# A change to a kernel

A Trainium2 kernel in raw Bass. Each change is traced through the code before it is run; then its result is given, and at the end why.

## The inputs

From the reference program:

~~~python
D_MODEL = 1024
BATCH = 1
SEQ = 512
DEPTH = 1
D_MIX = D_MODEL
EPS = 1e-6
ROPE_THETA = 10000.0
MLA_HEADS = 8
MLA_QK_NOPE = 64
MLA_QK_ROPE = 32
MLA_QK_DIM = MLA_QK_NOPE + MLA_QK_ROPE
MLA_V_DIM = 64
MLA_Q_RANK = 256
MLA_KV_RANK = 128
MLA_WIDTH = MLA_HEADS * MLA_V_DIM
ATTN_BLOCK = 128
RET_HEADS = 8
RET_HEAD_DIM = 64
RET_WIDTH = RET_HEADS * RET_HEAD_DIM
RET_CHUNK = 128
IN_SPLITS = (
    MLA_Q_RANK,
    MLA_KV_RANK,
    MLA_QK_ROPE,
    RET_WIDTH, RET_WIDTH, RET_WIDTH, RET_WIDTH,
)
IN_COLS = sum(IN_SPLITS)
PEER_HEADS = 8
PEER_N_KEYS = 128
PEER_N_EXPERTS = PEER_N_KEYS * PEER_N_KEYS
PEER_KEY_DIM = 256
PEER_HALF = PEER_KEY_DIM // 2
PEER_TOPK = 16
PEER_TOKEN_BLOCK = 128
DEPTH_2 = 2
N_MIXERS = 4
NORM_EPS = 1e-6
HEAD_DIM = 64
NEG_INF = -1e30
POOL_WINDOWS = (2, 4, 8, 16)
POOL_GROUP = D_MODEL // len(POOL_WINDOWS)
DIFF_HEADS = D_MODEL // (2 * HEAD_DIM)
DIFF_SUBLN_EPS = 1e-5
Q_BLOCK = 128
LRU_WIDTH = D_MODEL
LRU_BLOCKS = D_MODEL // HEAD_DIM
def setup_inputs(seed=0):
    out = dict(first_inputs(seed))
    for name, value in second_inputs(seed + 1).items():
        if name != "x":
            out[name + "_2"] = value
    return out
def setup_inputs(seed=0):
    import zlib
    import numpy as np
    out = dict(_drawn_inputs(seed))
    spreads = {}
    factors = {'g_q_norm': 8.0,
     'g_kv_norm': 3.652,
     'g_ret_norm': 11.146,
     'diff_lam_q1_2': 3.364,
     'ffn_conv_b_2': 4.471,
     'g_norm2': 4.142,
     'diff_lam_k2_2': 2.808}
    for name, (base, spread) in spreads.items():
        noise = np.random.default_rng([zlib.crc32(name.encode()), seed]).standard_normal(out[name].shape)
        drawn = base * np.exp(spread * noise) if base else spread * noise
        out[name] = jnp.asarray(drawn.astype(out[name].dtype))
    for name, factor in factors.items():
        out[name] = (out[name] * factor).astype(out[name].dtype)
    return out
~~~

## The kernel

This version passes the check below. Parts that the changes do not touch are left out, as marked.

~~~python
from contextlib import ExitStack
import numpy as np
import concourse.bass as bass
from concourse import mybir
F32 = mybir.dt.float32
F32R = mybir.dt.float32r
I32 = mybir.dt.int32
U32 = mybir.dt.uint32
ACT = mybir.ActivationFunctionType
ALU = mybir.AluOpType
AX = mybir.AxisListType.X
P = 128
D, T = 1024, 512
KT, TT = D // P, T // P
EPS = 1e-6
ROPE_THETA = 10000.0
MLA_H, NOPE, ROPE, MLA_V, Q_RANK = 8, 64, 32, 64, 256
MLA_QK = NOPE + ROPE
# ... lines 19 to 25 left out
FT = D_FF // P
WINDOWS = (2, 4, 8, 16)
# ... lines 28 to 33 left out
PEER_STEPS = N_EXP // 256
C_V = C_PEER + PEER_STEPS
C_POOL = C_V + PEER_STEPS
# ... lines 37 to 48 left out
ONES, IDENT, SWAP64, SWAP96, BLOCKMEAN, CAUSAL, IOTA = range(7)
NTAB = 7
# ... lines 51 to 57 left out
class Chain:
    def __init__(self, eng, sem):
        self.eng, self.sem, self.n = eng, sem, 0
    def __call__(self, ins):
        ins.then_inc(self.sem, 1)
        self.n = self.n + 1
        self.eng.wait_ge(self.sem, self.n)
def build(nc, A, O):
    out = O.get("out")
    with ExitStack() as ctx:
        def sb(name, shape, dt=F32, scope=ctx):
            return scope.enter_context(nc.sbuf_tensor("sb_" + name, shape, dt))
        def sem(name):
            return ctx.enter_context(nc.semaphore(name))
        def sems(stage, *names):
            return {n: sem(stage + "_" + n) for n in names}
        xT = sb("xT", [P, KT, T])
        hH = sb("hH", [P, KT, T], F32R)
        hL = sb("hL", [P, KT, T], F32R)
# ... lines 77 to 80 left out
        tab = sb("tab", [P, NTAB, P])
        mod = sb("mod", [P, 48])
        gain1 = sb("gain1", [P, KT])
        gain2 = sb("gain2", [P, KT])
        small = sb("small", [P, 16])
        scr = sb("scr", [P, 9, T])
        posi = sb("posi", [P, T], I32)
# ... lines 88 to 91 left out
        ps = ctx.enter_context(nc.psum_tensor("ps", [P, 8, T], F32))
        def col(name, i=0, n=1):
            o, m = VEC[name]
            assert i + n <= m
            return vec[:, o + i:o + i + n]
# ... lines 97 to 102 left out
        with ExitStack() as s2:
# ... lines 104 to 106 left out
            rope_r = sb("rope_r", [P, 2, T], scope=s2)
# ... lines 108 to 144 left out
        oneJ, oneI = [[scr[:, 4 * q + i, :].rearrange("p (t n) -> p t n", t=4) for i in range(4)] for q in range(2)]
        wa = [scr[:, m, :] for m in range(2)]
        gin = [scr[:, 2 + 2 * i:4 + 2 * i, :] for i in range(2)]
        PAD = 8
# ... lines 149 to 155 stand in the diff
            dv = sb("dv", [P, TT, D], scope=s9)
            rope_d = sb("rope_d", [P, 2, T], scope=s9)
        with ExitStack() as s10:
            gcv = [sb(f"gcv{i}", [P, T], scope=s10) for i in range(2)]
# ... lines 160 to 165 left out
        ld_const = sem("ld_const")
        ld_x = sem("ld_x")
        ld_ada = [sem(f"ld_ada{i}") for i in range(4)]
        ld_stage = [sem(f"ld_stage{i}") for i in range(STAGES)]
        w_hi = sem("w_hi")
        w_split = sem("w_split")
        w_begun = sem("w_begun")
        s_ada = sems("ada", "silu", "exp", "summed", "cols", "mod")
        s_norm = sems("norm", "sq", "sum", "rec", "root", "xr", "t", "hi", "lo")
# ... lines 175 to 182 left out
        def n_at(name, what):
            at = 0
            for n, tiles, split in NORMS:
                if n == name:
                    return at
                if what in ("rec", "root"):
                    at += 1
                elif what == "xr":
                    at += 0 if n in NORM_GAIN else tiles
# ... lines 192 to 200 stand in the diff
        s_rn = sems("retn", "mean", "cent", "sq", "var", "rec", "root", "gexp", "yn", "hi", "lo")
        s_mr = sems("mrope", "proj", "copied", "perm", "roped", "kr")
        s_mk = sems("mkv", "k", "kcopied", "v", "vcopied")
        s_ma = sems("mla", "scores", "negmax", "exp", "probs", "trans", "pt", "o", "hi", "lo")
        s_wo1 = sems("wout", "proj", "added")
        s_q = sems("query", "keys", "proj", "copied", "scores", "scopied", "top", "negbest", "gexp", "chosen",
                   "trans", "tcopied")
# ... lines 208 to 215 stand in the diff
        s_da = sems("diff", "lam", "scores", "negmax", "exp", "probs", "trans", "at", "o")
# ... lines 217 to 223 stand in the diff
            n = src.shape[-1]
            if k >= STAGES:
                sp.wait_ge(w_split, c - (STAGES - 1))
# ... lines 227 to 229 left out
        def split_hi(act, k, n=CHUNK, i=0, per=0):
# ... lines 231 to 233 left out
            act.activation(wH[k % SLOTS][:, 0:n], stage[k % STAGES][:, 0:n], ACT.Copy).then_inc(w_hi, 1)
        def split_lo(dve, k, n=CHUNK, i=0, per=0):
            dve.wait_ge(w_hi, k + 1 + i * per)
            dve.tensor_tensor(wL[k % SLOTS][:, 0:n], stage[k % STAGES][:, 0:n], wH[k % SLOTS][:, 0:n],
                              ALU.subtract).then_inc(w_split, 1)
# ... lines 239 to 252 left out
        def split_hi_at(act, k):
            if k < C_END:
                split_hi(act, k, chunk_len(k))
        def split_lo_at(dve, k):
            if k < C_END:
                split_lo(dve, k, chunk_len(k))
        def three(pe, dst, lh, ll, rh, rl, first, last, begins=False):
# ... lines 260 to 264 left out
        def product(pe, k, dst, cols, nkt, width, rH, rL, done, begins, arriving=None):
            wh = wH[k % SLOTS][:, 0:nkt * width].rearrange("p (k n) -> p k n", k=nkt)
            wl = wL[k % SLOTS][:, 0:nkt * width].rearrange("p (k n) -> p k n", k=nkt)
            for q in range(nkt):
                if arriving:
                    pe.wait_ge(*arriving(q))
                m = three(pe, dst, wh[:, q, cols], wl[:, q, cols], rH[:, q, :], rL[:, q, :], q == 0, q == nkt - 1,
                          begins and q == 0)
# ... lines 273 to 298 stand in the diff
            return [scr[:, 4 * q:4 * q + 4, :].rearrange("p b (k a) -> p (b k) a", a=TOPK) for q in range(2)]
        block = ctx.enter_context(nc.Block())
        @block.sync
        def _(sp):
            sp.dma_start(vec[:, :], A["vectors"]).then_inc(ld_const, 16)
            sp.dma_start(posi[:, :], A["positions_l"][:, 0:T].broadcast_to([P, T])).then_inc(ld_const, 16)
            sp.dma_start(lams[:, :, :].rearrange("p a b -> p (a b)"),
                         A["lams"].broadcast_to([P, 4 * HD])).then_inc(ld_const, 16)
            sp.dma_start(tab[:, :, :], A["tables"]).then_inc(ld_const, 16)
            for k in range(KT):
                if k == 4:
                    sp.dma_start(xT[:, :, :], A["x_l"]).then_inc(ld_x, 16)
                if k >= 4:
                    sp.wait_ge(s_ada["summed"], k - 3)
                sp.dma_start(ada[k % 4][:, :], A["w_ada_l"][k]).then_inc(ld_ada[k % 4], 16)
# ... lines 314 to 319 left out
            for r in range(16):
                if r < 2:
                    sp.wait_ge(w_split, C_UQ + r + 1)
                else:
                    sp.wait_ge(s_ada["summed"], KT + 2 * (r - 1))
                sp.dma_start(stage[r % 2][:, :], A["w_ada_l"][KT + r]).then_inc(ld_ada[r % 2], 16)
# ... lines 326 to 332 stand in the diff
            sp.wait_ge(s_wo1["added"], KT)
            sp.dma_start(keysT[:, :, :], A["keys_l"]).then_inc(s_q["keys"], 16)
            for k in range(2, 8):
                load(sp, C_QUERY + k, A["w_query_l"][k])
            for s in range(2):
                load(sp, C_PEER + s, A["u_l"][s])
# ... lines 339 to 346 left out
            for par in range(2):
                sp.dma_start(wg[par][:, :, :, :], wd_i[:, :, 4 * par:4 * par + 4, :]).then_inc(s_e[f"wg{par}"], 16)
# ... lines 349 to 355 left out
            def spread_load(s0, i=0):
                par = (s0 // 2) % 2
                sp.wait_ge(s_e["wa"], 2 * (s0 - 2) + 8 * i)
                sp.dma_start(wg[par][:, :, :, :], wd_i[:, :, bass.ds(2 * s0 + 8 * i, 4), :]
                             ).then_inc(s_e[f"wg{par}"], 16)
# ... lines 361 to 367 left out
            with sp.Fori(0, PEER_STEPS // 4 - 1) as i:
                for q in range(4):
                    load(sp, C_V + 3 + q + 4 * i, A["v_l"][4 * i + q + 3], C_V + 3 + q)
                    gate_load(2 + q, i)
                    if q % 2 == 1:
                        spread_load(3 + q, i)
            gate_load(PEER_STEPS - 2)
# ... lines 375 to 381 stand in the diff
                load(sp, c + 1, A["up_l"][l, 1])
                load(sp, c + 2, A["down_l"][l, 0])
                with sp.Fori(0, FT // 2 - 1) as i:
                    for q in range(2):
                        load(sp, c + 3 + 2 * q + 4 * i, A["up_l"][l, 2 * i + q + 2], c + 3 + 2 * q)
                        load(sp, c + 4 + 2 * q + 4 * i, A["down_l"][l, 2 * i + q + 1], c + 4 + 2 * q)
                load(sp, c + 2 * FT - 1, A["down_l"][l, FT - 1])
# ... lines 389 to 394 left out
            for k in range(KT):
                sp.wait_ge(s_norm["t"], n_at("final2", "t") + k + 1)
                sp.dma_start(out[:, k, :], xT[:, k, :]).then_inc(stored, 16)
            sp.wait_ge(stored, 16 * KT)
        @block.scalar
        def _(act):
            def norm(name, src, nkt, gains=None, shifts=None, dstH=None, dstL=None, ready=None, mod_at=None):
                s = s_norm
                for k in range(nkt):
                    if ready:
                        act.wait_ge(ready[0], ready[1] + k + 1)
                    if k >= 2:
                        act.wait_ge(s["sum"], n_at(name, "sum") + k - 1)
                    act.activation(scr[:, k % 2, :], src(k), ACT.Square).then_inc(s["sq"], 1)
                act.wait_ge(s["rec"], n_at(name, "rec") + 1)
                act.activation(scr[:, 3, :], scr[:, 4, :], ACT.Sqrt).then_inc(s["root"], 1)
                if mod_at:
                    act.wait_ge(s_ada["mod"], mod_at)
                if name in NORM_GAIN:
                    for k in range(nkt if dstH is not None else 0):
                        act.wait_ge(s["t"], n_at(name, "t") + k + 1)
                        act.activation(dstH[:, k, :], norm_out(k), ACT.Copy).then_inc(s["hi"], 1)
                    return
                for k in range(nkt):
                    act.wait_ge(s["xr"], n_at(name, "xr") + k + 1)
                    if k >= 2:
                        act.wait_ge(s["lo"], n_at(name, "lo") + k - 1)
                    d = scr[:, 7 + k % 2, :]
                    act.activation(d, scr[:, k % 2, :], ACT.Identity, scale=gains(k),
# ... lines 424 to 433 stand in the diff
            norm("norm1", lambda k: xT[:, k, :], KT, lambda k: gain1[:, k:k + 1], lambda k: mod[:, k:k + 1],
                 dstH=hH, dstL=hL, mod_at=2)
            split_hi_at(act, 0)
            split_hi_at(act, 1)
            def load_decay(h):
                if h >= 2:
                    act.wait_ge(s_rt["decayed"], TT * (h - 1))
                act.dma_start(decay[h % 2][:, :], A["decays"][h]).then_inc(s_rt[f"ld{h % 2}"], 16)
# ... lines 442 to 448 stand in the diff
                n = P if t < 3 else MLA_QK
                act.wait_ge(s_lat["proj"], t + 1)
                act.activation(lat[0:n, t, :], ps[0:n, t % 2, :], ACT.Copy).then_inc(s_lat["copied"], 1)
            for t in range(8):
                if t % 2 == 0:
                    split_hi_at(act, C_RQK + t // 2 + 2)
                act.wait_ge(s_rr["proj"], t + 1)
                act.activation(qk[:, t, :], ps[:, t % 2, :], ACT.Copy).then_inc(s_rr["copied"], 1)
# ... lines 457 to 459 left out
            for t in range(4):
                if t % 2 == 0:
                    split_hi_at(act, C_RG + t // 2 + 2)
                act.wait_ge(s_rp["proj"], t + 1)
# ... lines 464 to 470 left out
            for m in range(4):
# ... lines 472 to 475 left out
                act.activation(qk[:, m, :], ps[:, 4 + m % 2, :], ACT.Copy).then_inc(s_rt["ycopied"], 1)
            for b in range(2):
                act.wait_ge(s_rn["cent"], b + 1)
                act.activation(qk[:, 4 + 2 * b:6 + 2 * b, :], qk[:, 2 * b:2 * b + 2, :], ACT.Square
                               ).then_inc(s_rn["sq"], 1)
            for b in range(2):
                act.wait_ge(s_rn["rec"], b + 1)
                act.activation(qk[:, 4 + 2 * b:6 + 2 * b, :], qk[:, 4 + 2 * b:6 + 2 * b, :], ACT.Sqrt
                               ).then_inc(s_rn["root"], 1)
            for b in range(2):
                act.wait_ge(s_rn["yn"], b + 1)
                act.activation(hH[:, 4 + 2 * b:6 + 2 * b, :], qk[:, 2 * b:2 * b + 2, :], ACT.Copy
                               ).then_inc(s_rn["hi"], 1)
            act.wait_ge(s_rn["lo"], 2)
# ... lines 490 to 496 stand in the diff
            split_hi_at(act, C_OUT)
            for h in range(MLA_H):
                act.wait_ge(s_mk["k"], h + 1)
                act.activation(kh[0:NOPE, h, :], ps[0:NOPE, h % 2, :], ACT.Copy).then_inc(s_mk["kcopied"], 1)
            split_hi_at(act, C_OUT + 1)
            def mla_pt(u):
# ... lines 503 to 506 left out
                act.activation(scr[:, 2:2 + qt + 1, qt * P:(qt + 1) * P],
                               ps[:, 2 + u % 2, 0:(qt + 1) * P].rearrange("p (k n) -> p k n", n=P),
                               ACT.Copy).then_inc(s_ma["pt"], 1)
# ... lines 510 to 514 left out
            for u in range(MLA_H * TT):
# ... lines 516 to 519 left out
                act.activation(scr[:, u % 2, 0:n], ps[:, u % 2, 0:n], ACT.Exp, bias=stats[:, 1, u:u + 1],
                               scale=MLA_QK ** -0.5, accum_out=stats[:, 2, u:u + 1]).then_inc(s_ma["exp"], 1)
# ... lines 522 to 528 left out
            norm("norm2", lambda k: xT[:, k, :], KT, lambda k: gain2[:, k:k + 1], lambda k: mod[:, 24 + k:25 + k],
                 dstH=hH, dstL=hL,
                 ready=(s_wo1["added"], 0), mod_at=4)
# ... lines 532 to 601 left out
            def peer_act(s0, i=0, has_split=True):
                if has_split:
                    split_hi(act, C_V + s0 + 2, CHUNK, i, 4)
                for m in range(2):
                    act.wait_ge(s_e["wa"], 2 * s0 + m + 1 + 8 * i)
                    if s0 >= 2:
                        act.wait_ge(s_e["o"], s0 - 1 + 4 * i)
                    act.activation(waH[s0 % 2][m][:, :], wa[m], ACT.Copy).then_inc(s_e["hi"], 1)
            peer_act(0)
            peer_act(1)
            with act.Fori(0, PEER_STEPS // 4 - 1) as i:
                for q in range(4):
# ... lines 614 to 631 stand in the diff
                    k = c + 2 * s0 + 1 + q
                    split_hi(act, k, CHUNK if is_up(k - c) else D, i, 4)
                if not has_a:
                    return
# ... lines 636 to 642 left out
                act.activation(faH[s0 % 2][:, :], fa[s0 % 2][:, :], ACT.Copy).then_inc(s["hi"], 1)
# ... lines 644 to 652 left out
            norm("ffn0", lambda k: xT[:, k, :], KT, dstH=hH, dstL=hL,
                 ready=(s_p["added"], 0))
            ffn_scalar(0, C_FFN1)
            split_hi_at(act, C_QKV)
# ... lines 657 to 663 stand in the diff
                act.wait_ge(s_dr["proj"], t + 1)
                act.activation(dqk[:, t, :], ps[:, t % 2, :], ACT.Copy).then_inc(s_dr["copied"], 1)
            for k in range(4):
                split_hi_at(act, C_QKV + 8 + k + 2)
            act.wait_ge(s_da["lam"], 1)
            act.activation(small[:, 2:4], small[:, 0:2], ACT.Exp).then_inc(s_da["lam"], 1)
            def diff_at(u):
# ... lines 671 to 674 left out
                act.activation(scr[:, 5:9, qt * P:(qt + 1) * P],
                               ps[:, 4 + u % 2, :].rearrange("p (k n) -> p k n", n=P),
                               ACT.Copy).then_inc(s_da["at"], 1)
# ... lines 678 to 707 left out
            norm("ffn1", lambda k: xT[:, k, :], KT, dstH=hH, dstL=hL,
                 ready=(s_wo2["added"], 0))
            ffn_scalar(1, C_FFN2)
            norm("final2", lambda k: xT[:, k, :], KT,
                 ready=(s_f[1]["added"], KT * (FT - 1)))
        @block.vector
        def _(dve):
# ... lines 715 to 727 left out
            def norm(name, src, nkt, dst=None, dstL=None, dstH=None, rooted=False):
                s = s_norm
                if not rooted:
                    norm_root(name, nkt)
                if name in NORM_GAIN:
                    for k in range(nkt):
                        if dst is None and k >= 4:
                            dve.wait_ge(s["lo"], n_at(name, "lo") + k - 3)
                        dve.scalar_tensor_tensor(norm_out(k) if dst is None else dst(k), src(k),
                                                 col(NORM_GAIN[name], k), scr[:, 6, :], ALU.mult,
                                                 ALU.mult).then_inc(s["t"], 1)
                    return
                def low(k):
                    dve.wait_ge(s["hi"], n_at(name, "hi") + k + 1)
                    dve.tensor_tensor(dstL[:, k, :], scr[:, 7 + k % 2, :], dstH[:, k, :],
                                      ALU.subtract).then_inc(s["lo"], 1)
                for k in range(nkt):
                    if k >= 2:
                        dve.wait_ge(s["t"], n_at(name, "t") + k - 1)
                    dve.tensor_tensor(scr[:, k % 2, :], src(k), scr[:, 6, :], ALU.mult).then_inc(s["xr"], 1)
                    if dst is None and k >= 1:
# ... lines 749 to 755 stand in the diff
                mid = float((np.float32(mid).view(np.uint32) & np.uint32(0xFFFFF000)).view(np.float32))
                lo = float(np.float32(two_pi - hi - mid))
                ang, turn = scr[:, 5, :], scr[:, 6, :]
                chain(dve.tensor_copy(ang, positions))
                chain(dve.tensor_scalar(ang, ang, inv, None, ALU.mult))
                for q in range(2):
                    chain(dve.tensor_scalar(turn, ang, 1.0 / two_pi, 0.25 if q == 0 else 0.0, ALU.mult, ALU.add))
                    chain(dve.tensor_scalar(turn, turn, 12582912.0, None, ALU.add))
                    chain(dve.tensor_scalar(turn, turn, -12582912.0, None, ALU.add))
                    chain(dve.scalar_tensor_tensor(tabs(q), turn, -hi, ang, ALU.mult, ALU.add))
                    chain(dve.scalar_tensor_tensor(tabs(q), turn, -mid, tabs(q), ALU.mult, ALU.add))
# ... lines 767 to 774 stand in the diff
                chain(dve.tensor_tensor(tmp, swapped, tabs(1)[0:n], ALU.mult))
                chain(dve.tensor_tensor(x, x, tabs(0)[0:n], ALU.mult))
                dve.tensor_tensor(x, x, tmp, ALU.add).then_inc(done, 1)
# ... lines 778 to 781 left out
            dve.tensor_tensor(sc[:, :], sc1[:, :], col("c", 0, 8), ALU.mult).then_inc(s_ada["silu"], 1)
# ... lines 783 to 795 left out
            dve.tensor_tensor(mod[:, 0:16], ps[:, 0, 0:16], col("b_ada", 0, 16), ALU.add).then_inc(s_ada["mod"], 1)
            dve.wait_ge(s_ada["mod"], 1)
            def gain(g, scale, name):
                chain(dve.tensor_scalar(g[:, :], scale, 1.0, None, ALU.add))
                dve.tensor_tensor(g[:, :], g[:, :], col(name, 0, 8), ALU.mult).then_inc(s_ada["mod"], 1)
            gain(gain1, mod[:, 8:16], "g_norm1")
            norm("norm1", lambda k: xT[:, k, :], KT, dstL=hL, dstH=hH, rooted=True)
# ... lines 803 to 809 stand in the diff
                if t % 2 == 0:
                    split_lo_at(dve, C_RQK + t // 2 + 2)
                dve.wait_ge(s_rr["perm"], t + 1)
                rope(qk[:, t, :], ps[:, 2 + t % 2, :], lambda q: rope_r[:, q, :], P, s_rr["roped"])
                dve.wait_ge(s_rr["roped"], t + 1)
            norm("normq", lambda k: lat[:, k, :], 2, dst=lambda k: lat[:, k, :])
# ... lines 816 to 818 left out
            for j in range(8):
                c, tt = j // TT, j % TT
                dve.wait_ge(s_rp["proj"], 4 + j + 1)
# ... lines 822 to 859 left out
            for b in range(2):
                y = qk[:, 2 * b:2 * b + 2, :]
                dve.wait_ge(s_rn["mean"], 2 * b + 2)
                dve.tensor_tensor(y, y, ps[:, 6 * b:6 * b + 2, :], ALU.subtract).then_inc(s_rn["cent"], 1)
            for b in range(2):
                dve.wait_ge(s_rn["var"], 2 * b + 2)
                chain(dve.tensor_scalar(rv[:, 2 * b:2 * b + 2, :], ps[:, 4 - 2 * b:6 - 2 * b, :], EPS, None, ALU.add))
                dve.reciprocal(qk[:, 4 + 2 * b:6 + 2 * b, :], rv[:, 2 * b:2 * b + 2, :]).then_inc(s_rn["rec"], 1)
            for b in range(2):
                var, root = rv[:, 2 * b:2 * b + 2, :], qk[:, 4 + 2 * b:6 + 2 * b, :]
                tmp = scr[:, 1 + 2 * b:3 + 2 * b, :]
                dve.wait_ge(s_rn["root"], b + 1)
                chain(dve.tensor_tensor(tmp, var, root, ALU.mult))
                chain(dve.scalar_tensor_tensor(tmp, tmp, -0.5, root, ALU.mult, ALU.mult))
                chain(dve.scalar_tensor_tensor(tmp, tmp, 1.5, root, ALU.add, ALU.mult))
                chain(dve.tensor_tensor(tmp, tmp, scr[:, 5 + 2 * b:7 + 2 * b, :], ALU.mult))
                for m in (2 * b, 2 * b + 1):
# ... lines 877 to 883 stand in the diff
            dve.wait_ge(s_mr["kr"], 1)
            for h in range(MLA_H):
                dve.tensor_copy(kh[NOPE:MLA_QK, h, :], lat[NOPE:MLA_QK, 3, :]).then_inc(s_mr["kr"], 1)
# ... lines 887 to 906 left out
                dve.tensor_tensor(hL[:, m, :], ps[:, 4 + m % 2, :], hH[:, m, :], ALU.subtract).then_inc(s_ma["lo"], 1)
# ... lines 908 to 1037 left out
            def peer_dve(s0, i=0, has_split=True):
# ... lines 1039 to 1042 left out
                dve.wait_ge(s_e[f"ga{s0 % 2}"], 16 * (s0 // 2 + 1) + 32 * i)
                for m in range(2):
                    if s0 >= 1:
                        dve.wait_ge(s_e["lo"], 2 * s0 + m - 1 + 8 * i)
                    dve.tensor_tensor(wa[m].rearrange("p (b t) -> p b t", b=NTB),
                                      gin[s0 % 2][:, m, :].rearrange("p (b t) -> p b t", b=NTB),
                                      wg[par][:, :, 2 * (s0 % 2) + m, :], ALU.mult).then_inc(s_e["wa"], 1)
                for m in range(2):
                    dve.wait_ge(s_e["hi"], 2 * s0 + m + 1 + 8 * i)
                    dve.tensor_tensor(waL[s0 % 2][m][:, :], wa[m], waH[s0 % 2][m][:, :],
                                      ALU.subtract).then_inc(s_e["lo"], 1)
            peer_dve(0)
            peer_dve(1)
            with dve.Fori(0, PEER_STEPS // 4 - 1) as i:
                for q in range(4):
# ... lines 1058 to 1077 stand in the diff
                                         ALU.mult, ALU.add).then_inc(s_p["added"], 1)
            dve.wait_ge(s_p["added"], KT)
            def ffn_dve(l, c, s0, i=0, has_a=True, splits=2, has_o=True):
                s = s_f[l]
                def add(d):
                    dve.wait_ge(s["o"], KT * (s0 - 1) + d + 1 + 2 * KT * i)
                    if s0 >= 2:
                        dve.wait_ge(s["added"], KT * (s0 - 2) + d + 1 + 2 * KT * i)
                    dve.tensor_tensor(xT[:, d, :], xT[:, d, :], ps[:, 4 + d % 4, :], ALU.add).then_inc(s["added"], 1)
# ... lines 1087 to 1126 left out
            norm("ffn0", lambda k: xT[:, k, :], KT, dstL=hL, dstH=hH)
            ffn_vector(0, C_FFN1)
            split_lo_at(dve, C_QKV)
            split_lo_at(dve, C_QKV + 1)
# ... lines 1131 to 1137 stand in the diff
                dve.wait_ge(s_dr["perm"], t + 1)
                rope(dqk[:, t, :], ps[:, 2 + t % 2, :], lambda q: rope_d[:, q, :], P, s_dr["roped"])
                dve.wait_ge(s_dr["roped"], t + 1)
            for j in range(16):
# ... lines 1142 to 1146 left out
            for q in range(2):
                op = dve.tensor_tensor_reduce(out=sinkv[:, 0:HD], in0=lams[:, 2 * q, :], in1=lams[:, 2 * q + 1, :],
                                              scale=1.0, scalar=0.0, op0=ALU.mult, op1=ALU.add,
# ... lines 1150 to 1181 left out
            for b in range(DIFF_H // 2):
                if b + 1 < DIFF_H // 2:
                    subln_var(b + 1)
                var, tmp = dqk[:, 8 + 2 * b:10 + 2 * b, :], scr[:, 2 * (b % 2):2 * (b % 2) + 2, :]
                y = dqk[:, 2 * b:2 * b + 2, :]
                dve.wait_ge(s_dn["root"], b + 1)
# ... lines 1188 to 1190 left out
                dve.scalar_tensor_tensor(y, y, col("subln"), tmp, ALU.mult, ALU.mult).then_inc(s_dn["yn"], 1)
            for k in range(4):
                split_lo_at(dve, C_WO + k + 2)
                for j in range(2):
                    t = 2 * k + j
                    dve.wait_ge(s_wo2["proj"], t + 1)
                    dve.tensor_tensor(xT[:, t, :], xT[:, t, :], ps[:, 4 + t % 4, :], ALU.add).then_inc(s_wo2["added"], 1)
            dve.wait_ge(s_wo2["added"], KT)
            norm("ffn1", lambda k: xT[:, k, :], KT, dstL=hL, dstH=hH)
            ffn_vector(1, C_FFN2)
            dve.wait_ge(s_f[1]["added"], KT * FT)
# ... lines 1202 to 1208 stand in the diff
                    pool.tensor_tensor(dstL[:, k, :], norm_out(k) if src is None else src(k), dstH[:, k, :],
                                       ALU.subtract).then_inc(s_norm["lo"], 1)
            for b in range(2):
                pool.wait_ge(s_rn["hi"], b + 1)
                pool.tensor_tensor(hL[:, 4 + 2 * b:6 + 2 * b, :], qk[:, 2 * b:2 * b + 2, :],
# ... lines 1214 to 1220 stand in the diff
                pool.wait_ge(s_dn["hi"], b + 1)
                pool.tensor_tensor(hL[:, 2 * b:2 * b + 2, :], dqk[:, 2 * b:2 * b + 2, :], hH[:, 2 * b:2 * b + 2, :],
                                   ALU.subtract).then_inc(s_dn["lo"], 1)
            norm_low("ffn1", KT, hH, hL)
        @block.tensor
        def _(pe):
            def norm(name, nkt):
                s = s_norm
                for k in range(nkt):
                    pe.wait_ge(s["sq"], n_at(name, "sq") + k + 1)
                    pe.matmul(ps[:, norm_bank(name), :], tab[:, ONES, :], scr[:, k % 2, :], start=k == 0,
                              stop=k == nkt - 1).then_inc(s["sum"], 1)
# ... lines 1233 to 1254 left out
                    tile(C_LAT, t, ps[:, t % 2, :], s_lat["proj"], halves_of("norm1") if t == 0 else None)
# ... lines 1256 to 1267 left out
                    tile(C_RQK + t // 2, t % 2, ps[:, t % 2, :], s_rr["proj"])
# ... lines 1269 to 1280 left out
                tile(C_RG + t // 2, t % 2, ps[:, t % 2, :], s_rp["proj"])
# ... lines 1282 to 1358 left out
            for tt in range(TT):
# ... lines 1360 to 1362 left out
                dst = ps[:, 4 + tt % 2, :].rearrange("p (h n) -> p h n", n=MLA_V)
# ... lines 1364 to 1407 left out
                tile(C_OUT + t // 2, t % 2, ps[:, t % 4, :], s_wo1["proj"])
# ... lines 1409 to 1423 left out
                tile(C_QUERY + t // 2, t % 2, ps[:, t % 2, :], s_q["proj"], halves_of("norm2") if t == 0 else None)
# ... lines 1425 to 1472 left out
            def peer_pe(s0, i=0, first=False, last=False):
# ... lines 1474 to 1487 left out
                ins.then_inc(s_e["o"], 1)
            peer_pe(0, first=True)
            peer_pe(1)
            with pe.Fori(0, PEER_STEPS // 4 - 1) as i:
                for q in range(4):
# ... lines 1493 to 1506 stand in the diff
                    m = three(pe, ps[:, t % 4, :], wph[:, g, k, e], wpl[:, g, k, e], hH[:, 2 * g + k, :],
                              hL[:, 2 * g + k, :], k == 0, k == 1, t == 0 and k == 0)
                m.then_inc(s_p["proj"], 1)
# ... lines 1510 to 1517 left out
                        tile(k, m, ps[:, 2 * (s0 % 2) + m, :], s["proj"],
                             halves_of(f"ffn{l}") if c == k and m == 0 else None)
# ... lines 1520 to 1548 left out
                    tile(C_QKV + t // 2, t % 2, ps[:, t % 2, :], s_dr["proj"], halves_of("mix1") if t == 0 else None)
# ... lines 1550 to 1613 left out
                tile(C_WO + t // 2, t % 2, ps[:, 4 + t % 4, :], s_wo2["proj"],
                     (lambda q: (s_dn["lo"], q // 2 + 1)) if t == 0 else None)
# ... lines 1616 to 1622 left out
def constants():
    inv64 = np.float32(ROPE_THETA) ** (-np.arange(0, 64, 2, dtype=np.float32) / np.float32(64))
# ... lines 1625 to 1628 left out
    sign64 = np.where(p % 64 < 32, -1, 1).astype(np.float32)
    sign96 = np.where((p - NOPE) % 32 < 16, -1, 1).astype(np.float32)
# ... lines 1631 to 1644 left out
    recips = np.stack([1.0 / (np.clip(t + w - w // 2, 0, T) - np.clip(t - w // 2, 0, T)) for w in WINDOWS])
# ... lines 1646 to 1720 left out
~~~

## The check

Each version is built for the chip and then run in the instruction-level simulator with its race detector on. The run must end, and the outputs must be finite and agree with the reference within bounds. A version can fail by a data race, a semaphore race, a deadlock, NaN or inf, wrong values, a read of memory that it has not written, or a refusal by the build. The simulator fills memory that was never written with NaN and refuses most reads of bytes that still belong to an earlier tile.

## Change 1, to the kernel above

~~~diff
--- before.py
+++ after.py
@@ -149,7 +149,6 @@
         with ExitStack() as s8:
             hp = sb("hp", [P, KT, T + 2 * PAD], scope=s8)
             wbuf = [sb(f"wbuf{i}", [P, 2, T + 2 * PAD], scope=s8) for i in range(2)]
-            wbuf2 = [sb(f"wbuf2{i}", [P, 2, T + 2 * PAD], scope=s8) for i in range(2)]
             recips = sb("recips", [P, len(WINDOWS), T], scope=s8)
         with ExitStack() as s9:
             dqk = sb("dqk", [P, 16, T], scope=s9)
@@ -192,9 +191,7 @@
                 else:
                     at += tiles * split if what in ("hi", "lo") else tiles
         s_lat = sems("lat", "proj", "copied")
-        s_tr = sems("tabr", "arg", "sin")
-        s_tm = sems("tabm", "arg", "sin")
-        s_td = sems("tabd", "arg", "sin")
+        s_tab = sems("ropetab", "arg", "sin")
         s_rr = sems("rrope", "proj", "copied", "perm", "roped")
         s_rp = sems("rproj", "proj", "gate", "value")
         s_rt = sems("ret", "scores", "decayed", "y", "ycopied", "ld0", "ld1")
@@ -208,8 +205,7 @@
         s_w = sems("wbuild", "hits", "prod", "copied", "st0", "st1")
         s_u = sems("units", "a", "gelu", "st0", "st1")
         s_e = sems("peer", "wg0", "wg1", "ga0", "ga1", "wa", "hi", "lo", "o", "added")
-        s_p = sems("pool", "ld", "filled", "win_dve", "win_pool", "hi_dve", "hi_pool", "lo_dve", "lo_pool",
-                   "proj", "added")
+        s_p = sems("pool", "ld", "win", "hi", "lo", "proj", "added")
         s_f = [sems(f"ffn{i}_l", "proj", "conv", "gelu", "act", "hi", "lo", "o", "added") for i in range(2)]
         s_dr = sems("drope", "proj", "copied", "perm", "roped")
         s_dv = sems("dvals", "v", "copied")
@@ -217,7 +213,6 @@
         s_dn = sems("subln", "sq", "sum", "rec", "root", "yn", "hi", "lo")
         s_wo2 = sems("wo", "proj", "added")
         v_chain = sem("v_chain")
-        g_chain = sem("g_chain")
         stored = sem("stored")
         def load(sp, c, src, c0=None):
             k = c if c0 is None else c0
@@ -273,26 +268,6 @@
             m.then_inc(done, 1)
         def window(g):
             return scr[:, 2 * g:2 * g + 2, :]
-        def pool_windows(eng, groups, chained, buf, who):
-            eng.wait_ge(s_norm["t"], n_at("mix0", "t") + KT)
-            eng.wait_ge(s_p["ld"], 16)
-            width = T + 2 * PAD
-            for g in groups:
-                h2 = hp[:, 2 * g:2 * g + 2, :]
-                a = h2
-                for r in range(g + 1):
-                    e = 1 << r
-                    l, rt = (1, 0) if r == 0 else (e // 2, e // 2)
-                    chained(eng.tensor_tensor(buf[r % 2][:, :, e:width - e], a[:, :, e - l:width - e - l],
-                                              a[:, :, e + rt:width - e + rt], ALU.add))
-                    a = buf[r % 2]
-                rec = recips[:, g, :].unsqueeze(1).broadcast_to([P, 2, T])
-                mean = buf[(g + 1) % 2][:, :, 0:T]
-                chained(eng.tensor_tensor(mean, a[:, :, PAD:PAD + T], rec, ALU.mult))
-                eng.tensor_tensor(window(g), mean, h2[:, :, PAD:PAD + T], ALU.subtract).then_inc(s_p["win_" + who], 1)
-                eng.wait_ge(s_p["hi_" + who], g % 2 + 1)
-                eng.tensor_tensor(hL[:, 2 * g:2 * g + 2, :], window(g), hH[:, 2 * g:2 * g + 2, :],
-                                  ALU.subtract).then_inc(s_p["lo_" + who], 1)
         def sub_root(b):
             return dv[:, b, :].rearrange("p (h t) -> p h t", h=2)
         def pick_buffers():
@@ -326,7 +301,7 @@
             sp.wait_ge(s_ada["summed"], KT + 32)
             for k in range(4):
                 load(sp, C_OUT + k, A["w_out_l"][k])
-            sp.wait_ge(s_tm["arg"], 1)
+            sp.wait_ge(s_tab["arg"], 3)
             sp.dma_start(posi[:, :], A["positions_l"][:, T:2 * T].broadcast_to([P, T])).then_inc(ld_const, 16)
             load(sp, C_QUERY, A["w_query_l"][0])
             load(sp, C_QUERY + 1, A["w_query_l"][1])
@@ -375,7 +350,7 @@
             load(sp, C_V + PEER_STEPS - 1, A["v_l"][PEER_STEPS - 1])
             gate_load(PEER_STEPS - 1)
             load(sp, C_POOL, A["pool_l"])
-            sp.wait_ge(s_norm["t"], n_at("final1", "t") + KT)
+            sp.wait_ge(s_e["added"], KT)
             sp.dma_start(recips[:, :, :], A["recips"]).then_inc(s_p["ld"], 16)
             def ffn_loads(l, c):
                 load(sp, c, A["up_l"][l, 0])
@@ -424,10 +399,10 @@
                                    bias=shifts(k)).then_inc(s["t"], 1)
                     act.wait_ge(s["t"], n_at(name, "t") + k + 1)
                     act.activation(dstH[:, k, :], d, ACT.Copy).then_inc(s["hi"], 1)
-            def rope_tables(s, tabs):
+            def rope_tables(n, tabs):
                 for q in range(2):
-                    act.wait_ge(s["arg"], q + 1)
-                    act.activation(tabs(q), tabs(q), ACT.Sin).then_inc(s["sin"], 1)
+                    act.wait_ge(s_tab["arg"], 2 * n + q + 1)
+                    act.activation(tabs(q), tabs(q), ACT.Sin).then_inc(s_tab["sin"], 1)
             act.wait_ge(ld_const, 64)
             act.activation(sc1[:, :], col("c", 0, 8), ACT.Exp, scale=-1.0).then_inc(s_ada["exp"], 1)
             act.wait_ge(ld_x, 16)
@@ -442,7 +417,7 @@
             act.wait_ge(s_norm["lo"], n_at("norm1", "lo") + KT)
             load_decay(0)
             load_decay(1)
-            rope_tables(s_tr, lambda q: rope_r[:, q, :])
+            rope_tables(0, lambda q: rope_r[:, q, :])
             for t in range(4):
                 if t % 2 == 0:
                     split_hi_at(act, C_LAT + t // 2 + 2)
@@ -490,7 +465,7 @@
             for k in range(2):
                 act.activation(qnH[:, k, :], lat[:, k, :], ACT.Copy).then_inc(s_norm["hi"], 1)
             act.activation(kvH[:, 0, :], lat[:, 2, :], ACT.Copy).then_inc(s_norm["hi"], 1)
-            rope_tables(s_tm, lambda q: scr[:, 7 + q, :])
+            rope_tables(1, lambda q: scr[:, 7 + q, :])
             for h in range(MLA_H):
                 act.wait_ge(s_mr["proj"], h + 1)
                 act.activation(qh[0:MLA_QK, h, :], ps[0:MLA_QK, h % 2, :], ACT.Copy).then_inc(s_mr["copied"], 1)
@@ -614,18 +589,21 @@
                     peer_act(2 + q, i)
             for s in range(PEER_STEPS - 2, PEER_STEPS):
                 peer_act(s, has_split=s + 2 < PEER_STEPS)
-            norm("final1", lambda k: xT[:, k, :], KT,
-                 ready=(s_e["added"], 0))
-            act.wait_ge(s_norm["t"], n_at("final1", "t") + KT)
-            act.wait_ge(s_p["filled"], 1)
-            norm("mix0", lambda k: xT[:, k, :], KT)
-            split_hi_at(act, C_POOL)
-            for g in (0, 2, 1, 3):
-                who = "dve" if g >= 2 else "pool"
-                act.wait_ge(s_p["win_" + who], g % 2 + 1)
-                act.activation(hH[:, 2 * g:2 * g + 2, :], window(g), ACT.Copy).then_inc(s_p["hi_" + who], 1)
-            split_hi_at(act, C_POOL + 1)
-            split_hi_at(act, C_POOL + 2)
+            for k in range(3):
+                split_hi_at(act, C_POOL + k)
+            for k in range(KT):
+                act.wait_ge(s_e["added"], k + 1)
+                if k >= 2:
+                    act.wait_ge(s_norm["sum"], n_at("final1", "sum") + 2 * (k - 1))
+                act.activation(scr[:, 2 * (k % 2), :], xT[:, k, :], ACT.Square).then_inc(s_norm["sq"], 1)
+                act.activation(scr[:, 2 * (k % 2) + 1, :], xT[:, k, :], ACT.Square,
+                               scale=col("g_final", k)).then_inc(s_norm["sq"], 1)
+            for q in range(2):
+                act.wait_ge(s_norm["rec"], n_at("final1", "rec") + q + 1)
+                act.activation(scr[:, q, :], scr[:, (5, 7)[q], :], ACT.Sqrt).then_inc(s_norm["root"], 1)
+            for g in range(len(WINDOWS)):
+                act.wait_ge(s_p["win"], g + 1)
+                act.activation(hH[:, 2 * g:2 * g + 2, :], window(g), ACT.Copy).then_inc(s_p["hi"], 1)
             def ffn_act(l, c, s0, i=0, has_a=True, splits=2):
                 s = s_f[l]
                 for q in range(splits):
@@ -657,7 +635,7 @@
             split_hi_at(act, C_QKV + 1)
             norm("mix1", lambda k: xT[:, k, :], KT, dstH=hH, dstL=hL,
                  ready=(s_f[0]["added"], KT * (FT - 1)))
-            rope_tables(s_td, lambda q: rope_d[:, q, :])
+            rope_tables(2, lambda q: rope_d[:, q, :])
             for t in range(16):
                 if t % 2 == 0:
                     split_hi_at(act, C_QKV + t // 2 + 2)
@@ -749,7 +727,7 @@
                         low(k - 1)
                 if dst is None:
                     low(nkt - 1)
-            def rope_tables(s, tabs, positions, inv, sign):
+            def rope_tables(n, tabs, positions, inv, sign):
                 two_pi = 2.0 * np.pi
                 hi = float(np.float32(6.28125))
                 mid = float(np.float32(two_pi - hi))
@@ -767,8 +745,8 @@
                     chain(dve.scalar_tensor_tensor(tabs(q), turn, -lo, tabs(q), ALU.mult, ALU.add))
                     if q == 0:
                         chain(dve.tensor_scalar(tabs(q), tabs(q), float(np.pi / 2), None, ALU.add))
-                    dve.tensor_scalar(tabs(q), tabs(q), 3.1415925, -3.1415925, ALU.min, ALU.max).then_inc(s["arg"], 1)
-                dve.wait_ge(s["sin"], 2)
+                    dve.tensor_scalar(tabs(q), tabs(q), 3.1415925, -3.1415925, ALU.min, ALU.max).then_inc(s_tab["arg"], 1)
+                dve.wait_ge(s_tab["sin"], 2 * n + 2)
                 chain(dve.tensor_scalar(tabs(1), tabs(1), sign, None, ALU.mult))
             def rope(x, swapped, tabs, n, done):
                 tmp = scr[0:n, 0, :]
@@ -803,7 +781,7 @@
             split_lo_at(dve, 0)
             split_lo_at(dve, 1)
             dve.wait_ge(s_norm["lo"], n_at("norm1", "lo") + KT)
-            rope_tables(s_tr, lambda q: rope_r[:, q, :], posi[:, :], col("inv64"), col("sign64"))
+            rope_tables(0, lambda q: rope_r[:, q, :], posi[:, :], col("inv64"), col("sign64"))
             split_lo_at(dve, 2)
             split_lo_at(dve, 3)
             for t in range(8):
@@ -877,7 +855,7 @@
                     op = dve.scalar_tensor_tensor(qk[:, m, :], qk[:, m, :], col("g_ret", m), tmp[:, m - 2 * b, :],
                                                   ALU.mult, ALU.mult)
                 op.then_inc(s_rn["yn"], 1)
-            rope_tables(s_tm, lambda q: scr[:, 7 + q, :], posi[:, :], col("inv96"), col("sign96"))
+            rope_tables(1, lambda q: scr[:, 7 + q, :], posi[:, :], col("inv96"), col("sign96"))
             mla_tabs = lambda q: scr[:, 7 + q, :]
             dve.wait_ge(s_mr["perm"], 1)
             rope(lat[0:MLA_QK, 3, :], ps[0:MLA_QK, 2, :], mla_tabs, MLA_QK, s_mr["kr"])
@@ -1058,20 +1036,68 @@
                     peer_dve(2 + q, i)
             for s in range(PEER_STEPS - 2, PEER_STEPS):
                 peer_dve(s, has_split=s + 2 < PEER_STEPS)
+            for k in range(3):
+                split_lo_at(dve, C_POOL + k)
+            gain12 = gain1
+            chain(dve.tensor_tensor(gain12[:, :], col("g_final", 0, KT), col("mix0", 0, KT), ALU.mult))
             dve.wait_ge(s_e["o"], PEER_STEPS)
             for d in range(KT):
                 dve.scalar_tensor_tensor(xT[:, d, :], ps[:, d, :], mod[:, 40 + d:41 + d], xT[:, d, :], ALU.mult,
                                          ALU.add).then_inc(s_e["added"], 1)
             dve.wait_ge(s_e["added"], KT)
-            norm("final1", lambda k: xT[:, k, :], KT, dst=lambda k: xT[:, k, :])
+            chain(dve.memset(hp[:, :, 0:PAD], 0.0))
+            chain(dve.memset(hp[:, :, PAD + T:2 * PAD + T], 0.0))
+            def newton(root, var, first, n):
+                tmp = scr[:, 2, :]
+                dve.wait_ge(s_norm["root"], n_at("final1", "root") + n)
+                chain(dve.tensor_tensor(tmp, var, first, ALU.mult))
+                chain(dve.scalar_tensor_tensor(tmp, tmp, -0.5, first, ALU.mult, ALU.mult))
+                chain(dve.scalar_tensor_tensor(root, tmp, 1.5, first, ALU.add, ALU.mult))
+            dve.wait_ge(s_norm["sum"], n_at("final1", "sum") + 2 * KT)
+            var1, rec1, var2, rec2, root1, root2 = (scr[:, r, :] for r in (4, 5, 6, 7, 8, 3))
+            chain(dve.tensor_scalar(var1, ps[:, 0, :], 1.0 / D, EPS, ALU.mult, ALU.add))
+            dve.reciprocal(rec1, var1).then_inc(s_norm["rec"], 1)
+            dve.wait_ge(s_norm["rec"], n_at("final1", "rec") + 1)
+            chain(dve.scalar_tensor_tensor(var2, ps[:, 1, :], 1.0 / D, rec1, ALU.mult, ALU.mult))
+            chain(dve.tensor_scalar(var2, var2, EPS, None, ALU.add))
+            dve.reciprocal(rec2, var2).then_inc(s_norm["rec"], 1)
+            newton(root1, var1, scr[:, 0, :], 1)
+            newton(root2, var2, scr[:, 1, :], 2)
+            chain(dve.tensor_tensor(root2, root1, root2, ALU.mult))
+            for k in range(KT):
+                dve.scalar_tensor_tensor(hp[:, k, PAD:PAD + T], xT[:, k, :], gain12[:, k:k + 1], root2, ALU.mult,
+                                         ALU.mult).then_inc(s_norm["t"], 1)
             dve.wait_ge(s_norm["t"], n_at("final1", "t") + KT)
-            chain(dve.memset(hp[:, :, 0:PAD], 0.0))
-            dve.memset(hp[:, :, PAD + T:2 * PAD + T], 0.0).then_inc(s_p["filled"], 1)
-            norm("mix0", lambda k: xT[:, k, :], KT, dst=lambda k: hp[:, k, PAD:PAD + T])
-            split_lo_at(dve, C_POOL)
-            pool_windows(dve, (2, 3), lambda op: chain(op), wbuf, "dve")
-            split_lo_at(dve, C_POOL + 1)
-            split_lo_at(dve, C_POOL + 2)
+            for k in range(KT):
+                dve.scalar_tensor_tensor(xT[:, k, :], xT[:, k, :], col("g_final", k), root1, ALU.mult,
+                                         ALU.mult).then_inc(s_norm["t"], 1)
+            dve.wait_ge(s_norm["t"], n_at("final1", "t") + 2 * KT)
+            def window_low(g):
+                dve.wait_ge(s_p["hi"], g + 1)
+                dve.tensor_tensor(hL[:, 2 * g:2 * g + 2, :], window(g), hH[:, 2 * g:2 * g + 2, :],
+                                  ALU.subtract).then_inc(s_p["lo"], 1)
+            def edges(ap):
+                return ap.rearrange("p b (e n) -> p b e n", n=PAD)[:, :, 0:T // PAD:T // PAD - 1, :]
+            width = T + 2 * PAD
+            dve.wait_ge(s_p["ld"], 16)
+            for g, w in enumerate(WINDOWS):
+                h2 = hp[:, 2 * g:2 * g + 2, :]
+                a = h2
+                for r in range(g + 1):
+                    e = 1 << r
+                    l, rt = (1, 0) if r == 0 else (e // 2, e // 2)
+                    chain(dve.tensor_tensor(wbuf[r % 2][:, :, e:width - e], a[:, :, e - l:width - e - l],
+                                            a[:, :, e + rt:width - e + rt], ALU.add))
+                    a = wbuf[r % 2]
+                if g >= 1:
+                    window_low(g - 1)
+                total, h0 = a[:, :, PAD:PAD + T], h2[:, :, PAD:PAD + T]
+                chain(dve.scalar_tensor_tensor(window(g), total, 1.0 / w, h0, ALU.mult, ALU.subtract))
+                rec = edges(recips[:, g:g + 1, :]).broadcast_to([P, 2, 2, PAD])
+                mean = edges(wbuf[(g + 1) % 2][:, :, 0:T])
+                chain(dve.tensor_tensor(mean, edges(total), rec, ALU.mult))
+                dve.tensor_tensor(edges(window(g)), mean, edges(h0), ALU.subtract).then_inc(s_p["win"], 1)
+            window_low(len(WINDOWS) - 1)
             for t in range(KT):
                 dve.wait_ge(s_p["proj"], t + 1)
                 dve.scalar_tensor_tensor(xT[:, t, :], ps[:, t % 4, :], col("pool_scale", t), xT[:, t, :],
@@ -1131,7 +1157,7 @@
             dve.wait_ge(s_f[0]["added"], KT * FT)
             norm("mix1", lambda k: xT[:, k, :], KT, dstL=hL, dstH=hH)
             dve.wait_ge(ld_const, 80)
-            rope_tables(s_td, lambda q: rope_d[:, q, :], posi[:, :], col("inv64"), col("sign64"))
+            rope_tables(2, lambda q: rope_d[:, q, :], posi[:, :], col("inv64"), col("sign64"))
             for t in range(16):
                 if t % 2 == 0:
                     split_lo_at(dve, C_QKV + t // 2 + 2)
@@ -1202,7 +1228,6 @@
             norm("final2", lambda k: xT[:, k, :], KT, dst=lambda k: xT[:, k, :])
         @block.gpsimd
         def _(pool):
-            pool_chain = Chain(pool, g_chain)
             def norm_low(name, nkt, dstH, dstL, src=None):
                 for k in range(nkt):
                     pool.wait_ge(s_norm["hi"], n_at(name, "hi") + k + 1)
@@ -1214,7 +1239,6 @@
                                    hH[:, 4 + 2 * b:6 + 2 * b, :], ALU.subtract).then_inc(s_rn["lo"], 1)
             norm_low("normq", 2, qnH, qnL, lambda k: lat[:, k, :])
             norm_low("normkv", 1, kvH, kvL, lambda k: lat[:, 2, :])
-            pool_windows(pool, (0, 1), lambda op: pool_chain(op), wbuf2, "pool")
             norm_low("ffn0", KT, hH, hL)
             norm_low("mix1", KT, hH, hL)
             for b in range(DIFF_H // 2):
@@ -1493,14 +1517,19 @@
                     peer_pe(2 + q, i)
             for s in range(PEER_STEPS - 2, PEER_STEPS):
                 peer_pe(s, last=s == PEER_STEPS - 1)
-            norm("final1", KT)
-            norm("mix0", KT)
+            for k in range(KT):
+                for q in range(2):
+                    pe.wait_ge(s_norm["sq"], n_at("final1", "sq") + 2 * k + q + 1)
+                    if k == 0 and q == 1:
+                        pe.wait_ge(s_e["added"], 2)
+                    pe.matmul(ps[:, q, :], tab[:, ONES, :], scr[:, 2 * (k % 2) + q, :], start=k == 0,
+                              stop=k == KT - 1).then_inc(s_norm["sum"], 1)
             chunk(C_POOL)
             wph = wH[C_POOL % SLOTS][:, :].rearrange("p (g k n) -> p g k n", g=4, k=2)
             wpl = wL[C_POOL % SLOTS][:, :].rearrange("p (g k n) -> p g k n", g=4, k=2)
             for t in range(KT):
                 g, e = t // 2, slice((t % 2) * P, (t % 2 + 1) * P)
-                pe.wait_ge(s_p["lo_dve" if g >= 2 else "lo_pool"], g % 2 + 1)
+                pe.wait_ge(s_p["lo"], g + 1)
                 if t >= 4:
                     pe.wait_ge(s_p["added"], t - 3)
                 for k in range(2):
~~~

### Trace

1. Hunks in order.
- `wbuf2` goes from scope s8. The three rope semaphore sets become one `s_tab`. `s_p` shrinks to ld, win, hi, lo, proj, added. `g_chain`, `pool_windows` and `pool_chain` go.
- SP: the posi reload waits `s_tab["arg"]` 3. The recips load waits `s_e["added"]` KT instead of `s_norm["t"]`.
- ACT: rope waits become 2n+q+1. The final1 and mix0 norms become a pair of Squares per k into scr rows 0 to 3, then two Sqrts. The splits of C_POOL, +1, +2 move ahead of them.
- DVE: the splits of C_POOL, +1, +2 move ahead of the `s_e["added"]` loop. `gain12` reuses gain1. A fused norm uses scr rows 0 to 8 and ps banks 0 and 1. All four windows run on DVE, with edges redone through recips.
- GpSimd loses its windows.
- PE: 16 matmuls into banks 0 and 1. The pool projection waits `s_p["lo"]`.

2. Shared rope semaphore. DVE increments `arg` twice per table and waits `dve.wait_ge(s_tab["sin"], 2 * n + 2)`: 2, 4, 6. ACT waits arg 1,2 then 3,4 then 5,6. Could table 1 start before table 0 ends? DVE passes sin 2 first, so each level has one meaning.

3. Posi reload. It waits arg 3, which table 1's q=0 row raises. posi is read only by `chain(dve.tensor_copy(ang, positions))` at the head of that table, and the chain has waited for that copy before arg 3. Arg 3 is the old `s_tm` arg 1, shifted by table 0's two increments. The overwrite is ordered.

4. Norm counts. `n_at` counts the tiles of each norm for sq, sum and t, and one each for rec and root. Old final1 plus mix0 gave 16 sq, 16 sum, 16 t, 2 rec, 2 root. The new code gives 2·KT = 16 Squares, 16 matmuls, 8+8 scalings, 2 reciprocals and 2 Sqrts. The totals agree for later norms, given final1 and mix0 adjacent in NORMS, whose definition is left out.

5. PE banks. Bank 0 at k=0 follows sq 1, which follows `act.wait_ge(s_e["added"], k + 1)`, so DVE's read of ps bank 0 is over. Could bank 1 be written while DVE still reads it at d=1? `pe.wait_ge(s_e["added"], 2)` closes that. DVE reads banks 2 to 7 meanwhile, and separate banks do not collide.

6. Scr rows. At k=2 ACT rewrites rows 0 and 1 after sum 2·(2−1) = 2, so both k=0 matmuls are done. At k=7 it waits sum 12, covering k=5 on rows 2 and 3. DVE touches rows 4 to 8 only after sum 16. The Sqrts write rows 0 and 1 after rec, which also follows sum 16. Newton's tmp is row 2 and root2 is row 3. Window 0 writes rows 0 and 1 only after the t waits. root1 in row 8 is outside every window.

7. Arithmetic. With r1² = rec1, the second mean square is S2/D·rec1, which `var2` forms. hp takes x·g_final·g_mix0·r1·r2, and xT takes x·g_final·r1 afterwards, once hp's reads are awaited. The value of the ONES table and the VEC entry "mix0" are in left-out lines; nothing printed contradicts either.

8. Windows. For g=3, r runs 0..3 and leaves a = wbuf[1]; `mean` lies in wbuf[0], so it is not the total. `edges` selects blocks 0 and 63 of 64, eight columns each, which covers the half-window of at most 8. The edge write follows the chained whole-window write. All this is VectorE on SBUF, which is legal.

9. Moved splits, the remaining place. ACT now runs `for k in range(3): split_hi_at(act, C_POOL + k)` before its first `act.wait_ge(s_e["added"], k + 1)`. DVE runs `split_lo_at(dve, C_POOL + k)` for k = 0, 1, 2 before the loop that raises `s_e["added"]`. Are these three chunks in stage by then?

10. SP's order is `load(sp, C_POOL, A["pool_l"])`, then `sp.wait_ge(s_e["added"], KT)`, then the recips DMA, then the definition of `ffn_loads`. Chunk C_POOL is issued before the wait. The following chunks are the feed-forward ones, `load(sp, c, A["up_l"][l, 0])` and `c + 1`, inside `ffn_loads`, which can only be called after its definition and hence after the wait. C_FFN1's definition is left out, but the only load printed between the pool chunk and `ffn_loads` is the recips DMA, and `split_hi_at(act, C_POOL + 1)` immediately preceded the ffn stage in the old code, so chunks C_POOL+1 and C_POOL+2 are its first two.

11. Running it. SP issues C_POOL and stops at added ≥ 8. ACT splits C_POOL, then needs the landed data of C_POOL+1; the wait on `ld_stage` stands in the left-out lines of `split_hi`, and `ld_stage` is the semaphore the loads raise. DVE splits C_POOL low, then in `split_lo` meets `dve.wait_ge(w_hi, k + 1 + i * per)` with k = C_POOL+1, so it needs ACT's split of that chunk. Added is still 0, since its sole increments stand later in DVE's own program. DVE waits on ACT, ACT on the load, the load on SP, and SP on DVE.

12. Does anything break the ring? PE can finish `s_e["o"]` to PEER_STEPS, but that only releases a DVE wait not yet reached. `split_hi_at` skips only when k ≥ C_END, and these chunks lie well before the end. In the old order DVE raised added, and then t through its norm, before splitting C_POOL+1, so SP was freed in time. The Trainium skill's hang page names an unsatisfiable set of semaphore waits as a usual kernel-level cause; this is one.

13. Weighing. The counts, banks, rows and windows hold on the printed lines. The ring of step 11 arises on every schedule, before any of the fused norm executes. The forecast is a hang around chunk C_POOL+1, with SP held at `s_e["added"]`.

Verdict before the run: it deadlocks (chance of passing: 4 in 100).

### Result

The version deadlocked.

~~~text
DeadlockException: Deadlock detected!
simulate(): machine quiescent with 24 timeline(s) still parked — deadlock:
  core 0 I-11267: parked on SemWait { wait: SyncWait { sync_type: semaphore, id: 116, ant_name: Some("norm_sq"), wait_mode: sem_ge_imm, wait_value: Some(20), wait_reg: None }, receive_overhead_ns: 29 }
  core 0 I-1737: parked on SemWait { wait: SyncWait { sync_type: semaphore, id: 107, ant_name: Some("ld_stage1"), wait_mode: sem_ge_imm, wait_value: Some(1232), wait_reg: None }, receive_overhead_ns: 4 }
  core 0 I-333: parked on SemWait { wait: SyncWait { sync_type: semaphore, id: 199, ant_name: Some("peer_added"), wait_mode: sem_ge_imm, wait_value: Some(8), wait_reg: None }, receive_overhead_ns: 0 }
  core 0 I-5042: parked on SemWait { wait: SyncWait { sync_type: semaphore, id: 108, ant_name: Some("w_hi"), wait_mode: sem_ge_imm, wait_value: Some(154), wait_reg: None }, receive_overhead_ns: 7 }
  core 0 I-6857: parked on SemWait { wait: SyncWait { sync_type: semaphore, id: 122, ant_name: Some("norm_hi"), wait_mode: sem_ge_imm, wait_value: Some(20), wait_reg: None }, receive_overhead_ns: 35 }
[cut]
~~~

## Trying a fix

Step 11 found this ring: `peer_added` at 8 is SP's wait before the recips DMA, `ld_stage1` at 1232 (77 × 16) is likely ACT's wait for chunk 153, C_POOL + 1, and `w_hi` at 154 is DVE's. Recips must follow the first two feed-forward loads. The message is cut.

~~~diff
--- before.py
+++ after.py
@@ -351,9 +351,10 @@
             gate_load(PEER_STEPS - 1)
             load(sp, C_POOL, A["pool_l"])
-            sp.wait_ge(s_e["added"], KT)
-            sp.dma_start(recips[:, :, :], A["recips"]).then_inc(s_p["ld"], 16)
             def ffn_loads(l, c):
                 load(sp, c, A["up_l"][l, 0])
                 load(sp, c + 1, A["up_l"][l, 1])
+                if l == 0:
+                    sp.wait_ge(s_e["added"], KT)
+                    sp.dma_start(recips[:, :, :], A["recips"]).then_inc(s_p["ld"], 16)
                 load(sp, c + 2, A["down_l"][l, 0])
                 with sp.Fori(0, FT // 2 - 1) as i:
~~~

The loads of C_POOL + 1 and C_POOL + 2 now wait only for splits of chunks two places earlier, which precede the `added` loop, so DVE reaches it. Recips still waits for `added` 8 and is loaded once. The slot wait in the left-out lines of `split_hi` likely asks for no more than the last expert chunk, as `peer_act` already splits two chunks ahead. The fused norm and the window edges have not yet run; a value or race fault there remains the main risk. Chance of passing: 83 in 100.

The patched version failed with a data race.

~~~text
RaceCondition: Single-core race (core 0)
WRITE(sb_wbuf0) without proper synchronization with prior op READ(sb_wbuf0) which is DVE instruction #1868, but this WRITE is only synchronized with DVE instructions through #1867.
Prior Instruction I-5123 : DVE TensorTensor wait:S[v_chain]>=471 out=[dt.float32@sb_scr_set+1024:[[4608, 128], [512, 2], [504, 2], [1, 8]]] in=[dt.float32@sb_wbuf0_set:[[1056, 128], [528, 2], [504, 2], [1, 8]], dt.float32@sb_hp_set+1064:[[4224, 128], [528, 2], [504, 2], [1, 8]]] op=AluOpType.subtract  update:S[pool_win]++1
Current Instruction I-5124 : DVE TensorTensor out=[dt.float32@sb_wbuf0_set+1:[[1056, 128], [528, 2], [1, 526]]] in=[dt.float32@sb_hp_set+2112:[[4224, 128], [528, 2], [1, 526]], dt.float32@sb_hp_set+2113:[[4224, 128], [528, 2], [1, 526]]] op=AluOpType.add  update:S[v_chain]++1
~~~

### A second try, on top of the first

The first fault is gone: the run passed the loads and reached the windows, where a race that it hid shows. I-5123 subtracts at the edges of `window(1)` (scr offset 1024, hp offset 1064 = 2 × 528 + 8) and reads `mean`, which for g = 1 lies in `wbuf[(1 + 1) % 2]`, `wbuf[0]`. It raises `pool_win`, and DVE waits for nothing after it. I-5124 is window 2's first add (hp offset 2112 = 4 × 528); with r = 0 it writes `wbuf[0]`, having waited only for the chained op before the subtraction. The change's unchained edge write sets this off. For g = 0 and 2 `mean` lies in `wbuf[1]`, rewritten only after the chained r = 0 add; after g = 3 no window rewrites it. A wait for `s_p["win"]` at g + 1 orders every window and keeps ACT's signal.

~~~diff
--- before.py
+++ after.py
@@ -1099,4 +1099,5 @@
                 chain(dve.tensor_tensor(mean, edges(total), rec, ALU.mult))
                 dve.tensor_tensor(edges(window(g)), mean, edges(h0), ALU.subtract).then_inc(s_p["win"], 1)
+                dve.wait_ge(s_p["win"], g + 1)
             window_low(len(WINDOWS) - 1)
             for t in range(KT):
~~~

DVE waits for its own increment, just issued, so no ring can form, and the counts 1 to 4 match the four windows. The fused norm ran without a reported race, and its xT, hp and scr reuses are chained or awaited. `window_low` touches no `wbuf` and waits for ACT's copy. What is left includes the pool projection, the feed-forward stages behind it and the numeric comparison, none of which has been reached yet. Chance of passing: 88 in 100.

The patched version passed the check.

The run confirms both patches together in the simulator, not on a chip. They cure both faults. The early splits stay. The new place of the recips load relies on left-out calls of `ffn_loads`. The new wait is needed only at g = 1; elsewhere it gives up DVE running on without its own increment. The second forecast says "none of which has been reached yet"; `window_low(0)` stands before the racing add, so PE may have begun projection tile 0.

## Why change 1 failed

Two rules decide the case: the first is read from the code and borne out by the parked waits, the second is what the race message reports. A wait must not stand ahead of the work that its own increments need. Before the change SP's wait was for final1's `t`, which DVE raised before it split C_POOL, so SP was always released. A chip would hang too: the Trainium skill lists unsatisfiable semaphore waits as a cause of kernel-level hangs (not run).

The second rule is for buffers that one engine reuses: under the race detector, program order alone does not let DVE overwrite what its previous instruction reads; a wait or an explicit drain must cover that reader. What a chip would do with this overwrite was not run. In the old `pool_windows` the closing subtract also read `mean` unchained, but the wait for `hi_dve` or `hi_pool`, which followed the window's increment, stood before the next window's first add. The change moved that wait into `window_low(g - 1)`, behind those adds and one window late.

The trace in hindsight. The forecast was right. Steps 9 to 11 decided it. Step 3 is loose: posi "is read only by" the copy at the head of "that table". All three `rope_tables` calls on DVE read `posi[:, :]`; table 0's copy was already chained earlier, so the order still holds. Step 10 rested on the left-out C_FFN1 and step 11 on left-out lines of `split_hi`; the printed waits on `ld_stage1` and `w_hi` support both. Step 7 leaned on left-out ONES and "mix0"; the deadlock told nothing about them, and the pass of the patched version supports the arithmetic. Step 13 is false where it says that the windows hold on the printed lines: neither it nor step 8 asks about the last edge subtract, which is not chained. Once the ring was gone, the second run stopped at exactly that place, between g=1 and g=2, so the deadlock had hidden a real second fault. The counts in steps 4 to 6 recount correctly: 16 squares, and sum 12 at k=7.

To carry over. When a weight split is moved earlier on the consuming engines, check that the loading queue has no wait, ahead of that chunk's load, on an event those engines raise only after the split. When a wait is moved behind other work, check what else it ordered, such as the reuse of a scratch buffer.
